# A change to a kernel

A Trainium2 kernel in Tile. Each change is traced through the code before it is run; then its result is given, and at the end why.

## The inputs

From the reference program:

~~~python
D_MODEL = 1024
BATCH = 1
SEQ = 256
DEPTH = 1
NSA_HEADS = 8
NSA_KV_GROUPS = 2
NSA_HEAD_DIM = 64
NSA_WIDTH = NSA_HEADS * NSA_HEAD_DIM
NSA_KV_WIDTH = NSA_KV_GROUPS * NSA_HEAD_DIM
CMP_LEN = 32
CMP_STRIDE = 16
CMP_HIDDEN = 256
SEL_BLOCK = 64
SEL_TOPN = 16
WINDOW = 512
Q_BLOCK = 128
ROPE_THETA = 500000.0
ROPE_DIM = NSA_HEAD_DIM // 4
RET_HEADS = 4
RET_QK_DIM = 128
RET_V_DIM = 256
RET_QK_WIDTH = RET_HEADS * RET_QK_DIM
RET_V_WIDTH = RET_HEADS * RET_V_DIM
RET_CHUNK = 128
RET_ROPE_BASE = 10000.0
RMS_EPS = 1e-6
GN_EPS = 1e-6
PROJ_SIZES = (
    NSA_WIDTH,
    NSA_KV_WIDTH,
    NSA_KV_WIDTH,
    NSA_KV_WIDTH,
    NSA_KV_WIDTH,
    NSA_KV_WIDTH,
    NSA_KV_WIDTH,
    NSA_HEADS * 3,
    NSA_WIDTH,
    RET_QK_WIDTH,
    RET_QK_WIDTH,
    RET_V_WIDTH,
    RET_V_WIDTH,
    D_MODEL,
    D_MODEL,
)
PROJ_TOTAL = sum(PROJ_SIZES)
N_MEM = 256
SSD_EXPAND = 2
D_INNER = SSD_EXPAND * D_MODEL
SSD_HEAD_DIM = 64
SSD_HEADS = D_INNER // SSD_HEAD_DIM
def setup_inputs(seed=0):
    out = dict(first_inputs(seed))
    for name, value in second_inputs(seed + 1).items():
        if name != "x":
            out[name + "_2"] = value
    return out
def setup_inputs(seed=0):
    import zlib
    import numpy as np
    out = dict(_drawn_inputs(seed))
    spreads = {}
    factors = {'b_nsa_gate': 3.271,
     'cmp_pe_k': 8.0,
     'cmp_pe_v': 6.053,
     'norm_mix_2': 2.699,
     'conv_b_2': 3.283,
     'ssd_norm_2': 3.26,
     'q_a_norm_2': 8.0,
     'kv_a_norm_2': 6.017,
     'norm_xattn_2': 8.0,
     'norm_mem_2': 8.0,
     'b_router_group_2': 29.56,
     'b_router_expert_2': 34.92,
     'norm_final_2': 7.885,
     'd_skip_2': 3.025,
     'norm_moe_2': 8.0}
    for name, (base, spread) in spreads.items():
        noise = np.random.default_rng([zlib.crc32(name.encode()), seed]).standard_normal(out[name].shape)
        drawn = base * np.exp(spread * noise) if base else spread * noise
        out[name] = jnp.asarray(drawn.astype(out[name].dtype))
    for name, factor in factors.items():
        out[name] = (out[name] * factor).astype(out[name].dtype)
    return out
~~~

## The kernel

This version passes the check below. Parts that the changes do not touch are left out, as marked.

~~~python
import math
from contextlib import ExitStack
import numpy as np
import concourse.bacc as bacc
import concourse.bass as bass
import concourse.tile as tile
from concourse import mybir
from concourse.bass_utils import run_bass_kernel_spmd
F32 = mybir.dt.float32
F32R = mybir.dt.float32r
I32 = mybir.dt.int32
AF = mybir.ActivationFunctionType
# ... lines 13 to 15 left out
P = 128
NEG = -1.0e30
EPS = 1e-6
NA, NB = 9, 9
# ... lines 20 to 22 left out
        self.at, self.parts, self.n = {}, [], 0
# ... lines 24 to 26 left out
        self.at[name] = (self.n, a.shape[1])
# ... lines 28 to 31 left out
def constants():
# ... lines 33 to 44 left out
    pos = np.arange(256, dtype=f)
    ninv = (f(1.0) / (f(500000.0) ** (np.arange(0, 16, 2, dtype=f) / f(16)))).astype(f)
    nang = (pos[:, None] * ninv[None, :]).astype(f)
    rinv = (f(1.0) / (f(10000.0) ** np.linspace(0.0, 1.0, 64, dtype=f))).astype(f)
    rang = (pos[:, None] * rinv[None, :]).astype(f)
# ... lines 50 to 63 left out
    c.add("iota32", np.tile(np.arange(32, dtype=f)[None, :], (P, 1)))
# ... lines 65 to 74 left out
def prepare(inp):
# ... lines 76 to 80 left out
    a["pos"] = g["positions"].reshape(2, P).T
# ... lines 82 to 141 left out
class K:
    def __init__(self, tc, t, at, dump=None):
        self.tc, self.nc, self.t, self.at = tc, tc.nc, t, at
# ... lines 145 to 149 left out
    def sb(self, tag, shape, dt=F32):
        return self.pools[tag].tile(shape, dt, tag=tag, name=self.nm(tag))
    def ps(self, tag, shape):
        return self.pools[tag].tile(shape, F32, tag=tag, name=self.nm(tag))
    def c(self, name, which="cst"):
        o, n = self.at[which][name]
        return self.tiles[which][:, o:o + n]
# ... lines 157 to 273 left out
    def rope(self, out, x, heads, half, cos, sin):
        nc = self.nc
        cb = cos[:, None, :].to_broadcast([P, heads, half])
        sb = sin[:, None, :].to_broadcast([P, heads, half])
        x1, x2 = x[:, :, 0:half], x[:, :, half:2 * half]
        t1 = self.sb("a2", [P, 2, heads, half])
        tt = nc.vector.tensor_tensor
        tt(t1[:, 0], x2, sb, OP.mult)
        tt(t1[:, 1], x1, sb, OP.mult)
        tt(out[:, :, 0:half], x1, cb, OP.mult)
        tt(out[:, :, half:2 * half], x2, cb, OP.mult)
        tt(out[:, :, 0:half], out[:, :, 0:half], t1[:, 0], OP.subtract)
        tt(out[:, :, half:2 * half], out[:, :, half:2 * half], t1[:, 1], OP.add)
    def softmax(self, ps, n, keys, scale, mask, factor=None):
        nc = self.nc
        s = self.sb("a2", [P, n, keys])
        p = self.sb("a2", [P, n, keys])
        st = self.sb("st", [P, 3, n])
        for i in range(n):
            nc.vector.tensor_tensor_reduce(out=s[:, i], in0=ps[:, i], in1=mask, scale=-scale, scalar=3.0e38,
                                           op0=OP.add, op1=OP.min, accum_out=st[:, 0, i:i + 1])
        for i in range(n):
            nc.scalar.activation(p[:, i], s[:, i], AF.Exp, bias=st[:, 0, i:i + 1], scale=-1.0,
                                 accum_out=st[:, 1, i:i + 1])
        nc.vector.reciprocal(st[:, 2], st[:, 1])
        if factor is not None:
            nc.vector.tensor_tensor(st[:, 2], st[:, 2], factor, OP.mult)
        for i in range(n):
            nc.vector.tensor_scalar(p[:, i], p[:, i], st[:, 2, i:i + 1], None, OP.mult)
        return p
    def turned(self, p, t, pt):
        nc = self.nc
        if t == 0:
            tp = self.ps("pb", [P, 2, P])
            for b in range(2):
                nc.tensor.transpose(tp[:, b], p[:, b], self.ident)
            nc.scalar.activation(pt[:, :, 0:P], tp, AF.Copy)
        else:
            tp = self.ps("pb", [P, 2, 256])
            for b in range(2):
                for kt in range(2):
                    nc.tensor.transpose(tp[:, b, kt * P:(kt + 1) * P], p[:, b, kt * P:(kt + 1) * P], self.ident)
            nc.scalar.activation(pt[:, :, P:384], tp, AF.Copy)
    def run(self):
        self.pools, self.tiles = {}, {}
        with ExitStack() as outer:
            self.run_in(outer)
    def run_in(self, outer):
        tc, nc, t = self.tc, self.nc, self.t
        def pool(tag, bufs, ctx=outer, **kw):
            self.pools[tag] = ctx.enter_context(tc.tile_pool(name=tag, bufs=bufs, **kw))
        pool("one", 1)
        one = self.pools["one"]
        self.x0 = one.tile([P, 2, 1024], F32, tag="x0", name="x0")
        for i in range(2):
            nc.sync.dma_start(out=self.x0[:, i], in_=t["x"][:, i * 1024:(i + 1) * 1024])
        self.ident = one.tile([P, P], F32, tag="ident", name="ident")
        nc.scalar.dma_start(out=self.ident, in_=t["ident"])
        for which in ("vec", "cst"):
            n = t[which].shape[1]
            self.tiles[which] = one.tile([P, n], F32, tag=which, name=which)
            nc.scalar.dma_start(out=self.tiles[which], in_=t[which])
        n = t["row"].shape[1]
        self.tiles["row"] = one.tile([P, n], F32, tag="row", name="row")
        nc.scalar.dma_start(out=self.tiles["row"], in_=t["row"][0].partition_broadcast(P))
        self.mhalf = one.tile([P, 8], F32, tag="mhalf", name="mhalf")
        nc.gpsimd.memset(self.mhalf, -0.5)
        pool("dram", 1, space=bass.MemoryType.DRAM)
        for tag, bufs in (("sm", 10), ("st", 6)):
            pool(tag, bufs)
        with ExitStack() as late, ExitStack() as ctx:
            pool("pa", 3, ctx, space=PSUM)
            pool("pb", 5, ctx, space=PSUM)
            for tag, bufs in (("w4", 5), ("hl", 4), ("a16", 2)):
                pool(tag, bufs, ctx)
            with ExitStack() as mid:
                for tag, bufs in (("a2", 9), ("a1", 6), ("a8", 7), ("a4", 9)):
                    pool(tag, bufs, mid, side="right")
                self.block1()
                self.block2()
            pool("wa", NA, late, side="right", reuse_waits="tile")
            self.weights = self.experts()
            self.ahead = []
            with ExitStack() as mid:
                for tag, bufs in (("a8", 4), ("a4", 2), ("a2", 2)):
# ... lines 359 to 365 stand in the diff
            self.moe()
    def block1(self):
        nc = self.nc
        x = [self.x0[:, 0], self.x0[:, 1]]
        hh = self.normed(x, self.c("gpre", "vec"))
        h = self.chunks(hh)
        ncos, nsin = (self.c(n).rearrange("p (t d) -> p t d", t=2) for n in ("ncos", "nsin"))
        kcv = self.sb("a4", [P, 2, 512])
        def ev_k(t, ps):
            nc.scalar.activation(kcv[:, t], ps, AF.Copy)
            self.rope(kcv[:, t, 0:384].rearrange("p (g d) -> p g d", g=6), ps[:, 0:384].rearrange("p (g d) -> p g d", g=6),
                      6, 8, ncos[:, t], nsin[:, t])
        vsw = self.sb("a2", [P, 2, 256])
        gate = self.sb("a1", [P, 2, 24])
        def ev_v(t, ps):
            nc.scalar.activation(vsw[:, t], ps[:, 0:256], AF.Copy)
            nc.vector.tensor_tensor(gate[:, t], ps[:, 256:280], self.c("bgate", "row"), OP.add)
            nc.scalar.activation(gate[:, t], gate[:, t], AF.Tanh, scale=0.5)
            nc.vector.tensor_scalar(gate[:, t], gate[:, t], 0.5, 0.5, OP.mult, OP.add)
        qn = self.sb("a4", [P, 2, 512])
        def ev_q(t, ps):
            nc.scalar.activation(qn[:, t], ps, AF.Copy)
            self.rope(qn[:, t].rearrange("p (h d) -> p h d", h=8), ps.rearrange("p (h d) -> p h d", h=8),
                      8, 8, ncos[:, t], nsin[:, t])
        s = {}
        zn = self.sb("a4", [P, 4, 256])
        def ev_zn(j, ps):
            tz = self.sb("a2", [P, 2, 256])
            nc.scalar.activation(tz, ps, AF.Tanh, scale=0.5)
            nc.vector.scalar_tensor_tensor(zn[:, 2 * j:2 * j + 2], tz, 1.0, ps, OP.add, OP.mult)
        rcos, rsin = (self.c(n).rearrange("p (t d) -> p t d", t=2) for n in ("rcos", "rsin"))
        qk = []
        def ev_r(i):
            def ev(t, ps):
                if t == 0:
                    qk.append(self.sb("a4", [P, 2, 512]))
                self.rope(qk[i][:, t].rearrange("p (h d) -> p h d", h=4), ps.rearrange("p (h d) -> p h d", h=4),
                          4, 64, rcos[:, t], rsin[:, t])
            return ev
        def ev_gate(key, jo):
            def ev(j, ps):
                if key not in s:
                    s[key] = self.sb("a8", [P, 8, 256])
                nc.scalar.activation(s[key][:, 4 * jo + 2 * j:4 * jo + 2 * j + 2], ps, AF.Tanh, scale=0.5)
            return ev
        def ev_vr(nt):
            def ev(t, ps):
                if "v" not in s:
                    s["v"] = self.sb("a8", [P, 2, 1024])
                nc.scalar.activation(s["v"][:, t, 512 * nt:512 * nt + 512], ps, AF.Copy)
            return ev
        def ev_zr(nt):
            def ev(t, ps):
                tz = self.sb("a2", [P, 512])
                nc.scalar.activation(tz, ps, AF.Tanh, scale=0.5)
                nc.vector.scalar_tensor_tensor(tz, tz, 1.0, ps, OP.add, OP.mult)
                o = s["og"][:, t, 512 * nt:512 * nt + 512]
                nc.vector.tensor_tensor(o, o, tz, OP.mult)
            return ev
        def early():
            yield from self.tokmaj("w1", 0, 4, 2, 512, h, ev_k)
            yield from self.tokmaj("w1b", 0, 4, 2, 280, h, ev_v)
            yield from self.tokmaj("w1", 4, 4, 2, 512, h, ev_q)
            yield from self.featmaj("w1", 8, 4, 2, h, ev_zn)
            for i in range(2):
                yield from self.tokmaj("w1", 12 + 4 * i, 4, 2, 512, h, ev_r(i))
            for nt in range(2):
                yield from self.tokmaj("w1", 20 + 4 * nt, 4, 2, 512, h, ev_vr(nt))
        def late():
            for key, i0 in (("ta", 36), ("tb", 44)):
                for jo in range(2):
                    yield from self.featmaj("w1", i0 + 4 * jo, 4, 2, h, ev_gate(key, jo))
        def last():
            for nt in range(2):
                yield from self.tokmaj("w1", 28 + 4 * nt, 4, 2, 512, h, ev_zr(nt))
        main = early()
        script, oT = self.nsa(kcv, qn, vsw, gate)
        self.weave(script, main)
        self.finish(main)
        self.dump("oT", oT)
# ... lines 446 to 524 left out
        T, at = [], []
# ... lines 526 to 643 left out
    def nsa(self, kcv, qn, vsw, gate):
# ... lines 645 to 717 left out
        def out(hh):
            def f():
# ... lines 720 to 734 left out
                for i in range(n):
                    for g in range(2):
                        sl, l, r = ops[g][i]
                        nc.tensor.matmul(po[64 * g:64 * g + 64, sl], l, r, start=(i == 0), stop=(i == n - 1))
                nc.vector.tensor_copy(oT[:, hh], po)
            return f
        flow = [(hh, g, t) for hh in range(4) for g in range(2) for t in range(2)]
# ... lines 742 to 756 left out
    def trig(self):
        nc, one = self.nc, self.pools["one"]
        pi = one.tile([P, 2], I32, tag="pi", name="pi")
        nc.scalar.dma_start(out=pi, in_=self.t["pos"])
        pf = one.tile([P, 2], F32, tag="pf", name="pf")
        nc.vector.tensor_copy(pf, pi)
        w = one.tile([P, 5, 2, 16], F32, tag="trig", name="trig")
# ... lines 764 to 781 left out
    def block2(self):
# ... lines 783 to 821 left out
        def tile_z(g):
            def f():
                z = s["z", g] = self.sb("a4", [P, 4, 256])
                def ev(j, ps):
                    th = self.sb("a2", [P, 2, 256])
                    nc.scalar.activation(th, ps, AF.Tanh, scale=0.5)
                    nc.vector.scalar_tensor_tensor(z[:, 2 * j:2 * j + 2], th, 1.0, ps, OP.add, OP.mult)
# ... lines 829 to 865 left out
        half = self.pools["one"].tile([P, 2, 16], F32, tag="half", name="half")
# ... lines 867 to 886 left out
    def steps(self, v):
        nc = self.nc
        keep = self.pools["one"].tile([P, 3, 64], F32, tag="steps", name="steps")
        m, a, an = (keep[:, i] for i in range(3))
# ... lines 891 to 920 left out
        def spill():
# ... lines 922 to 925 left out
            self.acum = self.pools["dram"].tile([64, P], F32, tag="acum", name="acum")
            nc.sync.dma_start(out=self.acum, in_=at)
        return [softplus, sums, spill]
    def conv(self, nt, u, blk, out):
# ... lines 930 to 932 left out
        def ev(j, ps):
            th = self.sb("a2", [P, 2, 256])
# ... lines 935 to 941 left out
            nc.scalar.activation(th, o, AF.Tanh, scale=0.5)
            nc.vector.scalar_tensor_tensor(o, th, 1.0, o, OP.add, OP.mult)
        return self.featmaj("w2", 4 * nt, 4, 2, u, ev)
    def mla(self, qan, ckn, kpe, steps):
# ... lines 946 to 1011 left out
        def out(hf, pr):
            def f():
                po = self.ps("pb", [P, 256])
                pt, v = s["pt", hf, pr], s["v"]
                for i, (sl, kt, pc) in enumerate(((slice(0, P), 0, slice(0, P)), (slice(P, 256), 0, slice(P, 256)),
                                                  (slice(P, 256), 1, slice(256, 384)))):
                    for b in range(2):
                        c = (8 * hf + 2 * pr + b) * 64
                        nc.tensor.matmul(po[64 * b:64 * b + 64, sl], v[:, kt, c:c + 64], pt[:, b, pc],
# ... lines 1021 to 1024 left out
        flow = [(hf, pr, t) for hf in range(2) for pr in range(4) for t in range(2)]
# ... lines 1026 to 1039 left out
    def ssd(self, g, s, dth, half, ys, need_z):
# ... lines 1041 to 1087 left out
        def outs(j):
            def f():
                xd, xe, dec, moff, xs = v["xd"], v["xe"], v["dec"], v["moff"], s["xs", g]
                po = self.ps("pb", [P, 2, 256])
                for b in range(2):
                    for i, (x, m, sl) in enumerate(((xd[:, 0], dec[0], slice(0, P)), (xd[:, 1], dec[1], slice(P, 256)),
                                                    (xe, moff, slice(P, 256)))):
                        for q in range(2):
                            hh = 4 * j + 2 * b + q
                            nc.tensor.matmul(po[64 * q:64 * q + 64, b, sl], x[:, hh * 64:hh * 64 + 64], m[:, hh],
# ... lines 1098 to 1140 left out
    def memory_keys(self):
        nc = self.nc
        self.mt = self.pools["dram"].tile([P, 2, 8, 256], F32, tag="mt", name="mt")
# ... lines 1144 to 1149 left out
        self.mk = self.pools["dram"].tile([P, 8, 256], F32, tag="mk", name="mk")
# ... lines 1151 to 1157 left out
    def cross(self):
        nc = self.nc
        vec = lambda n: self.c(n, "vec")
        self.wr = self.pools["one"].tile([P, 8, 36], F32, tag="wr", name="wr")
# ... lines 1162 to 1242 left out
    def moe(self):
        nc = self.nc
        x = self.x0
        self.fetch(NA + NB - len(self.ahead) - 1)
        th = self.sb("th", [P, 2, 1024], F32R)
        tl = self.sb("th", [P, 2, 1024], F32R)
        xn = self.sb("m8", [P, 2, 1024])
        tT = self.sb("m8", [P, 2, 8, P])
        wr = self.wr
        lg = self.sb("m1", [P, 2, 36])
# ... lines 1253 to 1270 left out
        for t in range(2):
            nc.scalar.activation(th[:, t], xn[:, t], AF.Copy)
        io = self.c("iota32")
        tt, ts, stt, red = nc.vector.tensor_tensor, nc.vector.tensor_scalar, nc.vector.scalar_tensor_tensor, nc.vector.tensor_reduce
        def first_max(v, n, mx, hot):
            red(out=mx, in_=v, axis=AX.X, op=OP.max)
            tt(hot, v, mx[:, :, None].to_broadcast([P, 2, n]), OP.is_equal)
            cand = self.sb("sm", [P, 2, n])
            idx = self.sb("sm", [P, 2])
            ib = io[:, None, 0:n].to_broadcast([P, 2, n])
            stt(cand, hot, -64.0, ib, OP.mult, OP.add)
            red(out=idx, in_=cand, axis=AX.X, op=OP.min)
            ts(idx, idx, 64.0, None, OP.add)
            tt(hot, ib, idx[:, :, None].to_broadcast([P, 2, n]), OP.is_equal)
        rt = self.sb("m1", [P, 256])
        o = [0]
        def tmp(*shape):
            n = int(np.prod(shape))
            a = rt[:, o[0]:o[0] + n]
            o[0] += n
            return a if len(shape) == 1 else a.rearrange("p (a b) -> p a b", a=shape[0])
        keep = self.sb("keep", [P, 3, 2, 32])
        cho, cmb, pos = (keep[:, i] for i in range(3))
        gmx, ghot = tmp(2), tmp(2, 4)
        first_max(lg[:, :, 0:4], 4, gmx, ghot)
        gb = ghot[:, :, :, None].to_broadcast([P, 2, 4, 8])
        em = self.sb("m1", [P, 2, 4, 8])
        tt(em, lg[:, :, 4:36].rearrange("p t (g e) -> p t g e", g=4), gb, OP.mult)
        ein = tmp(2, 8)
        red(out=ein, in_=em.rearrange("p t g e -> p t e g"), axis=AX.X, op=OP.add)
        m1, m2, h1, h2 = tmp(2), tmp(2), tmp(2, 8), tmp(2, 8)
        first_max(ein, 8, m1, h1)
        stt(ein, h1, -3.0e38, ein, OP.mult, OP.add)
        first_max(ein, 8, m2, h2)
        both, wgt = tmp(2, 8), tmp(2, 8)
        tt(both, h1, h2, OP.add)
        for t in range(2):
            tt(cho[:, t].rearrange("p (g e) -> p g e", g=4), gb[:, t], both[:, t:t + 1].to_broadcast([P, 4, 8]), OP.mult)
        pp = self.ps("pb", [P, 3, 32])
        nc.tensor.matmul(pp[:, 0], self.c("stri"), cho[:, 0], start=True, stop=True)
        nc.tensor.matmul(pp[:, 1], self.c("stri"), cho[:, 1], start=True, stop=False)
        nc.tensor.matmul(pp[:, 1], self.c("ones"), cho[:, 0], start=False, stop=True)
        for t in range(2):
            tt(tl[:, t], xn[:, t], th[:, t].bitcast(F32), OP.subtract)
        stt(pos, cho, -4096.0, pp[:, 0:2], OP.mult, OP.add)
        ts(pos, pos, 4096.0, None, OP.add)
        acc = [[self.ps("pa", [P, 512]) for _ in range(2)] for _ in range(2)]
        gain = self.c("norm_moe", "vec")
        for q in range(8):
            if q % 2 == 0:
                sel = self.sb("sl", [P, 2, 8, 32], F32R)
                for t in range(2):
                    es = slice(4 * q, 4 * q + 8)
                    tt(sel[:, t], pos[:, t, es][:, :, None].to_broadcast([P, 8, 32]), io[:, None, :].to_broadcast([P, 8, 32]),
                       OP.is_equal)
                xg = self.sb("m8", [P, 8, 256])
                for c in range(0, 8, 2):
                    ps = self.ps("pb", [P, 2, 256])
                    for b in range(2):
                        cs = slice((c + b) * P, (c + b + 1) * P)
                        for i, (src, t) in enumerate(((th, 0), (tl, 0), (th, 1), (tl, 1))):
                            nc.tensor.matmul(ps[:, b], src[:, t, cs], sel[:, t].rearrange("p e s -> p (e s)"),
                                             start=(i == 0), stop=(i == 3))
                    for b in range(2):
                        nc.scalar.activation(xg[:, c + b], ps[:, b], AF.Copy, scale=gain[:, c + b:c + b + 1])
            if q == 0:
                ge, gs, gw = tmp(2, 4), tmp(2), tmp(2)
                tt(ge, lg[:, :, 0:4], gmx[:, :, None].to_broadcast([P, 2, 4]), OP.subtract)
                nc.scalar.activation(ge, ge, AF.Exp)
                red(out=gs, in_=ge, axis=AX.X, op=OP.add)
                nc.vector.reciprocal(gw, gs)
                w1, w2 = tmp(2), tmp(2)
                tt(w2, m2, m1, OP.subtract)
                nc.scalar.activation(w2, w2, AF.Exp)
                ts(w1, w2, 1.0, None, OP.add)
                nc.vector.reciprocal(w1, w1)
                tt(w1, w1, gw, OP.mult)
                tt(w2, w2, w1, OP.mult)
                tt(h1, h1, w1[:, :, None].to_broadcast([P, 2, 8]), OP.mult)
                tt(h2, h2, w2[:, :, None].to_broadcast([P, 2, 8]), OP.mult)
                tt(wgt, h1, h2, OP.add)
                for t in range(2):
                    tt(cmb[:, t].rearrange("p (g e) -> p g e", g=4), gb[:, t], wgt[:, t:t + 1].to_broadcast([P, 4, 8]), OP.mult)
# ... lines 1354 to 1368 stand in the diff
                c = slice(512 * half, 512 * half + 512)
                self.sumsq(x[:, t, c], ss[:, half:half + 1], y[:, t, c])
            tt(ss[:, 0:1], ss[:, 0:1], ss[:, 1:2], OP.add)
            r = self.rstd(ss[:, 0:1], 1024)
            for half in range(2):
                c = slice(512 * half, 512 * half + 512)
                stt(y[:, t, c], x[:, t, c], r, nf[:, c], OP.mult, OP.mult)
                (nc.sync if half else nc.scalar).dma_start(out=self.t["out"][0, t * P:(t + 1) * P, c], in_=y[:, t, c])
    def experts(self):
        nc = self.nc
        n = 0
        for q in range(8):
            for i in range(3):
                w = []
                for e in range(4):
                    w.append(self.sb("wa" if n % (NA + NB) < NA else "wb", [P, 2048]))
                    n += 1
                    if i == 2 and q == 7:
                        continue
                    nc.sync.dma_start(out=w[e], in_=self.t["wgu"][2 * (4 * q + e) + i] if i < 2 else self.t["wdn"][4 * q + e])
                    yield w[e]
        for half in range(2):
            c = slice(512 * half, 512 * half + 512)
            for e in range(4):
                src = self.t["wdn"][28 + e].rearrange("p (k n) -> p k n", k=2)
                nc.sync.dma_start(out=w[e].rearrange("p (k n) -> p k n", k=2)[:, :, c], in_=src[:, :, c])
        yield from w
    def fetch(self, n=1):
        for _ in range(n):
            w = next(self.weights, None)
            if w is not None:
                self.ahead.append(w)
# ... lines 1401 to 1411 stand in the diff
            nc.tensor.matmul(ps, self.c("ones"), cho[:, t], start=(t == 0), stop=(t == 1))
        nc.vector.tensor_copy(cnt, ps)
        ts(ng, cnt, 32.0, None, OP.is_gt)
        for r in range(2, 8):
            stt(ng, cnt, 32.0 * r, ng, OP.is_gt, OP.add)
        nc.vector.tensor_copy(ca, ng)
        for d in (1, 2, 4, 8, 16):
            nc.vector.tensor_copy(cb[:, 0:d], ca[:, 0:d])
# ... lines 1420 to 1430 stand in the diff
            one = v[:, 3:5].rearrange("p a b -> p (a b)")
            ts(hot, ca, it, None, OP.is_gt)
            ts(j1, cx, it, None, OP.is_gt)
            tt(hot, hot, j1, OP.subtract)
            tt(j1, hot, io, OP.mult)
            red(out=one[:, 0:1], in_=j1, axis=AX.X, op=OP.add)
            nc.vector.tensor_copy(ints[:, 1], one[:, 0:1])
            e = nc.values_load(ints[0:1, 1, 0:1], engines=[mybir.EngineType.SP], min_val=0, max_val=31)
            wu = [self.sb("m8", [P, 4, 512]) for _ in range(2)]
            wd = self.sb("m8", [P, 2, 1024])
            gu = self.t["wgu"].rearrange("(e i) p n -> e i p n", i=2)
            for i in range(2):
                nc.sync.dma_start(out=wu[i].rearrange("p k n -> p (k n)"), in_=gu[bass.ds(e, 1), i].rearrange("o p n -> p (o n)"))
            nc.sync.dma_start(out=wd.rearrange("p k n -> p (k n)"), in_=self.t["wdn"][bass.ds(e, 1)].rearrange("o p n -> p (o n)"))
            tt(j1, hot, cx, OP.mult)
            red(out=one[:, 1:2], in_=j1, axis=AX.X, op=OP.add)
            tt(one[:, 1:2], it, one[:, 1:2], OP.subtract)
            ts(one[:, 1:2], one[:, 1:2], 1.0, 32.0, OP.add, OP.mult)
            sel = self.sb("m1", [P, 2, 32], F32R)
            for t in range(2):
                tt(j1, hot, pos[:, t], OP.mult)
                red(out=one[:, 2 + t:3 + t], in_=j1, axis=AX.X, op=OP.add)
                tt(j2, hot, cmb[:, t], OP.mult)
                red(out=one[:, 4 + t:5 + t], in_=j2, axis=AX.X, op=OP.add)
                tt(one[:, 2 + t:3 + t], one[:, 2 + t:3 + t], one[:, 1:2], OP.subtract)
                ts(sel[:, t], io, one[:, 2 + t:3 + t], None, OP.is_equal)
            nc.vector.tensor_scalar(it, it, 1.0, None, OP.add)
            ps = self.ps("pb", [P, 8, 32])
            for c in range(8):
                cs = slice(c * P, c * P + P)
                for i, (src, t) in enumerate(((th, 0), (tl, 0), (th, 1), (tl, 1))):
                    nc.tensor.matmul(ps[:, c], src[:, t, cs], sel[:, t], start=(i == 0), stop=(i == 3))
            xg = self.sb("m1", [P, 8, 32])
            tt(xg, ps, self.c("norm_moe", "vec")[:, :, None].to_broadcast([P, 8, 32]), OP.mult)
            pg = self.ps("pb", [32, 512])
            for k in range(8):
                nc.tensor.matmul(pg, xg[:, k], wu[k // 4][:, k % 4], start=(k == 0), stop=(k == 7))
            pw = self.ps("pb", [32, 2])
            s32 = sel.bitcast(F32)
            for t in range(2):
                nc.tensor.matmul(pw[:, 0:1], s32[:, t], one[:, 4 + t:5 + t], start=(t == 0), stop=(t == 1))
            cw = self.sb("sm", [32, 1])
            ts(cw, pw[:, 0:1], 0.5, None, OP.mult)
            a = self.sb("m1", [32, 256])
            nc.scalar.activation(a, pg[:, 0:256], AF.Tanh, scale=0.5)
            stt(a, a, 1.0, pg[:, 0:256], OP.add, OP.mult)
            stt(a, a, cw, pg[:, 256:512], OP.mult, OP.mult)
            pa = self.ps("pb", [P, 2, 32])
            for k in range(2):
                nc.tensor.transpose(pa[:, k], a[:, k * P:(k + 1) * P], self.ident[0:32, 0:32])
            aT = self.sb("m1", [P, 2, 32])
            nc.vector.tensor_copy(aT, pa)
            pT = self.ps("pb", [32, 256])
            for t in range(2):
                nc.tensor.transpose(pT[:, t * P:(t + 1) * P], s32[:, t], self.ident)
            sT = self.sb("m1", [32, 256])
            nc.vector.tensor_copy(sT, pT)
            for half in range(2):
                c = slice(512 * half, 512 * half + 512)
                py = self.ps("pb", [32, 512])
                for k in range(2):
                    nc.tensor.matmul(py, aT[:, k], wd[:, k, c], start=(k == 0), stop=(k == 1))
                y = self.sb("sl", [32, 512])
                nc.vector.tensor_copy(y, py)
                for t in range(2):
                    po = self.ps("pb", [P, 512])
                    nc.tensor.matmul(po, sT[:, t * P:(t + 1) * P], y, start=True, stop=True)
                    tt(self.x0[:, t, c], po, self.x0[:, t, c], OP.add)
    def quad(self, q, xg, sel, cmb, acc):
        nc = self.nc
        up = [self.slab().rearrange("p (k n) -> p k n", k=4) for _ in range(8)]
        dn = [self.slab().rearrange("p (k n) -> p k n", k=2) for _ in range(4)]
        s32 = sel.bitcast(F32).rearrange("p t e s -> p t (e s)")
        pw = self.ps("pb", [P, 4])
        for t in range(2):
            nc.tensor.matmul(pw, s32[:, t], cmb[:, t, 4 * q:4 * q + 4], start=(t == 0), stop=(t == 1))
        wj = self.sb("sm", [P, 4])
        cw = self.sb("sm", [P, 1])
        nc.vector.scalar_tensor_tensor(wj, pw, 0.5, self.c("quad"), OP.mult, OP.mult, accum_out=cw)
        pT = self.ps("pb", [P, 256])
        for t in range(2):
            nc.tensor.transpose(pT[:, t * P:(t + 1) * P], s32[:, t], self.ident)
        sT = self.sb("m1", [P, 256], F32R)
# ... lines 1514 to 1519 left out
        a = self.sb("m1", [P, 256])
# ... lines 1521 to 1526 left out
        aT = self.sb("m1", [P, 2, P])
        nc.vector.tensor_copy(aT, pa)
        y = self.sb("m8", [P, 2, 1024], F32R)
# ... lines 1530 to 1541 left out
def build(arrays, at, dumps=None, upto=None):
# ... lines 1543 to 1556 left out
    arrays, at = prepare(inputs)
# ... lines 1558 to 1560 left out
~~~

## The check

Each version is built for the chip and then run in the instruction-level simulator with its race detector on. The run must end, and the outputs must be finite and agree with the reference within bounds. A version can fail by a data race, a semaphore race, a deadlock, NaN or inf, wrong values, a read of memory that it has not written, or a refusal by the build. The simulator fills memory that was never written with NaN and refuses most reads of bytes that still belong to an earlier tile. Tile gives a tile its slot at its first write; tiles of one tag take their slots in the order in which the code first writes them, while other ready work may be reordered; a deadlock over slots is found when the kernel is built. The race detector takes semaphore waits and drains, with what follows from them, as order. Queue order serves between TensorE's matmuls and transposes, except in the row-tile case below; on another engine it does not order a compute instruction's write after an earlier compute instruction's read, whatever the distance. It also counts as data races, when nothing orders them, two engines on one PSUM bank and 32-partition quadrant, reads included; two matmuls from different row tiles of one tiling mode into one bank and quadrant; and two Pool instructions in which different Q7 cores both read or both write the same 16 partitions, the cores being counted from each operand's start partition. A wait on an engine's compute instruction covers its earlier compute instructions. Most reads of SBUF or PSUM bytes last written under another tensor's name are refused, padding included.

## Change 1, to the kernel above

~~~diff
--- before.py
+++ after.py
@@ -359,7 +359,7 @@
                     pool(tag, bufs, mid, reuse_waits="tile")
                 self.cross()
             ctx.close()
-            for tag, bufs in (("th", 2), ("m8", 3), ("keep", 1), ("m1", 10), ("sl", 2), ("wb", NB)):
+            for tag, bufs in (("th", 2), ("m8", 3), ("keep", 2), ("m1", 8), ("nf", 1), ("sl", 2), ("wb", NB)):
                 pool(tag, bufs, late, reuse_waits="tile")
             pool("pa", 4, late, space=PSUM, reuse_waits="tile")
             pool("pb", 4, late, space=PSUM, reuse_waits="tile")
@@ -1354,15 +1354,16 @@
                 self.dump("cmb", cmb)
             j = 4 * (q % 2)
             self.quad(q, xg[:, :, 32 * j:32 * j + P], sel[:, :, j:j + 4], cmb, acc)
-            if q == 3:
-                self.overflow(cho, pos, cmb, th, tl)
-        nf = self.sb("m8", [P, 1024])
+            if q == 0:
+                rounds = self.rounds(cho)
+        nf = self.sb("nf", [P, 1024])
         nc.scalar.dma_start(out=nf, in_=self.t["nfin"][0].partition_broadcast(P))
-        y = self.sb("m8", [P, 2, 1024])
         for half in range(2):
             c = slice(512 * half, 512 * half + 512)
             for t in range(2):
                 tt(x[:, t, c], acc[t][half], x[:, t, c], OP.add)
+        self.overflow(rounds, pos, cmb, th, tl)
+        y = self.sb("m8", [P, 2, 1024])
         for t in range(2):
             ss = self.sb("sm", [P, 2])
             for half in range(2):
@@ -1401,11 +1402,10 @@
     def slab(self):
         self.fetch()
         return self.ahead.pop(0)
-    def overflow(self, cho, pos, cmb, th, tl):
-        nc, tc = self.nc, self.tc
-        io = self.c("iota32")
-        tt, ts, stt, red = nc.vector.tensor_tensor, nc.vector.tensor_scalar, nc.vector.scalar_tensor_tensor, nc.vector.tensor_reduce
-        w = self.sb("m1", [P, 5, 32])
+    def rounds(self, cho):
+        nc = self.nc
+        tt, ts, stt = nc.vector.tensor_tensor, nc.vector.tensor_scalar, nc.vector.scalar_tensor_tensor
+        w = self.sb("keep", [P, 5, 32])
         cnt, ng, ca, cb, cx = (w[:, i] for i in range(5))
         ps = self.ps("pb", [P, 32])
         for t in range(2):
@@ -1420,11 +1420,16 @@
             tt(cb[:, d:], ca[:, d:], ca[:, :32 - d], OP.add)
             ca, cb = cb, ca
         tt(cx, ca, ng, OP.subtract)
-        ints = self.sb("m1", [P, 2, 1], I32)
+        ints = self.pools["one"].tile([P, 2, 1], I32, tag="ints", name="ints")
         nc.vector.tensor_copy(ints[:, 0], ca[:, 31:32])
-        it = self.sb("m1", [P, 1])
+        it = self.pools["one"].tile([P, 1], F32, tag="it", name="it")
         nc.vector.memset(it, 0.0)
-        rounds = nc.values_load(ints[0:1, 0, 0:1], min_val=0, max_val=15)
+        return nc.values_load(ints[0:1, 0, 0:1], min_val=0, max_val=15), ca, cx, ints, it
+    def overflow(self, more, pos, cmb, th, tl):
+        nc, tc = self.nc, self.tc
+        rounds, ca, cx, ints, it = more
+        io = self.c("iota32")
+        tt, ts, stt, red = nc.vector.tensor_tensor, nc.vector.tensor_scalar, nc.vector.scalar_tensor_tensor, nc.vector.tensor_reduce
         with tc.For_i(0, rounds):
             v = self.sb("m1", [P, 6, 32])
             hot, j1, j2 = v[:, 0], v[:, 1], v[:, 2]
~~~

### Trace

1. The hunks, in order.
 - Pools: `keep` 1 to 2 buffers, `m1` 10 to 8, a new tag `nf` with 1 buffer. `th`, `m8`, `sl`, `wb`, `pa` and `pb` keep their counts.
 - `moe`: the call at q == 3 goes. `rounds = self.rounds(cho)` follows quad 0. `nf` moves from `m8` to its own tag. The `acc` adds into `x` now come before `overflow`, and `y` is taken after it.
 - `overflow` is split. `rounds` builds `w` (now in `keep`), `cnt, ng, ca, cb, cx`, and one `pb` tile.
 - `ints` and `it` move from `m1` to pool `one`. `values_load` of the trip count moves to `rounds`. The results are passed on as a tuple and unpacked in `overflow`.

2. Slot sizes. The `keep` tile is 3·2·32·4 = 768 B, and `w` is 5·32·4 = 640 B, so it fits the 768 B slot. The largest printed `m1` tile is 256 floats, 1024 B. `nf` is 4096 B. The change is +768 − 2048 + 4096 = +2816 B, plus two padded small tiles in `one` (32 B each).

3. Does that overflow SBUF? The late pools that can be counted are:
 - `wa` 9·8192 = 73728 and `wb` 73728
 - `th` 16384, `m8` 24576
 - `keep` 1536, `m1` 8192, `nf` 4096, `sl` 4096
 
 These sum to 206336 B. `x0` adds 8192, giving 214528 B, and `ident` 512 gives 215040 B. That is above 208 KiB = 212992 B. The same sum for the passing code is 212224 B before `cst`, whose `stri` and `ones` alone are at least 1024 B wide together, so it too exceeds 212992 B. The limit for this build is therefore higher than 208 KiB; the active memory is 229376 B. `vec`, `row`, the rest of `cst`, `sm` and `st` are not fully printed, so the total cannot be formed. About 14 KB lies between 215040 and the active size. This stays a residual risk and is not a finding.

4. `keep` rotation. The first tile holds `cho, cmb, pos`, and `cmb` and `pos` are read in the loop, so it lives to the end. The second tile is `w`; `ca` and `cx` are read in the loop. Two live tiles meet two buffers and no third is requested. With one buffer this would have been a cycle. Count 2 closes it.

5. Is `m1` at 8 enough? In order: `lg`, `rt`, `em`, then quad 0's `sT`, `a`, `aT`. `lg` and `rt` are last read in the `if q == 0` block, which comes before `self.quad(0, ...)`. `em` is read once by `red`. Any `m1` tiles in lines 1253 to 1270 and inside `quad`'s gaps are not printed. The visible long-lived ones are two, leaving six. Formerly `w`, `ints` and `it` also held three `m1` slots during the loop. Now none does.

6. Loop body on `m1`: `v`, `sel`, `xg`, `a`, `aT`, `sT`. That is six tiles even if all are live. `v` is needed through `one[:, 4 + t]` in the `pw` matmul, and `sel` through the `pT` transposes. Six fit in eight, with nothing held from outside, so no slot cycle exists.

7. `m8`, three slots. In a quad the live tiles are `xg` (one per two quads) and `y`. After quad 7 both are finished by their matmuls. The loop then takes `wu[0]`, `wu[1]`, `wd`: exactly three. Would a tile be held across it? Formerly `nf` and `y` came after the loop. If `nf` had stayed in `m8` and been written before the loop, only two slots would remain for three tiles; it now sits in tag `nf`. `y = self.sb("m8", [P, 2, 1024])` is requested after `overflow` and first written by `sumsq` later. Closed.

8. `th`, two slots: `th` and `tl` are the only two and are read in the loop's gather matmuls. No further `th` tile is taken. `sl`: `sel` of quads 6 and 7 is done before the loop; loop `y` of [32, 512] is 2048 B, the same as 2·8·32·4. Two per trip, two slots.

9. PSUM: `pa` 4 and `pb` 4 banks make 8. `rounds` takes one `pb` tile [P, 32] after quad 0, copied to `cnt` at once. `acc` holds all four `pa` banks with open groups through quad 7. The count matmuls with `start=(t == 0)` clear bits only in their own bank; the Trainium skill's PSUM page limits a first matmul's clearing to its bank and the written quadrants. The `acc` sums keep their bits. Each loop `pb` tile is evacuated before later reuse, and the loop no longer runs inside open `acc` groups.

10. Counting by hand. `ca`, `cb` start as w[2], w[3]. For d = 1, 2, 4, 8, 16 there are five swaps, so `ca` ends at w[3] and `cb` at w[2]. `cx` is w[4] = `ca − ng`. The return carries the Python names after the swaps, so `ca` is the final scan. `cb[:, 0:d]` and `cb[:, d:]` together cover all 32 columns each pass. No unwritten element is read.

11. Is `cho` still intact after quad 0? It is slice 0 of `keep`; the q == 0 block writes only `cmb`, slice 1. `pos`, slice 2, is written before the loop over q. The inputs to `rounds` match what q == 3 saw.

12. Names. `rounds` uses `tt, ts, stt`, all defined there; neither `red` nor `io` occurs in its printed body. `overflow` redefines `io` and `red` and unpacks `rounds, ca, cx, ints, it`. The loop uses `hot, ca, it, cx, ints, pos, cmb, th, tl`, all bound. `self.rounds` stays a method, since the local in `moe` does not replace it.

13. `ints` and `it`. `ints[:, 0]` is written by VectorE before `values_load` reads partition 0. `ints[:, 1]` is written each trip before the SP load. `it` is memset to 0 and incremented once per trip after its reads. For a middle trip, say it = 2, `ca > 2` minus `cx > 2` marks the one expert whose interval holds 2. At the last trip, it = rounds − 1 still falls below `ca[31]`. With zero trips nothing reads `it` or `ints[:, 1]`. Both have their own tag in `one`, which stays open to the end; `wr` shows late allocations in that pool.

14. The early register load. The value is loaded on every engine after quad 0 and used at `For_i` after quad 7. Could an engine wait in a cycle? The load needs `ints`, which depends on `cho` and the count matmuls, not on any later weight DMA. SP may pause prefetch, but quad 0's slabs were issued earlier in program order. No cycle. `max_val=15` is unchanged.

15. Order on `x0`. The `acc` adds read PSUM and write `x[:, t, c]`, then loop trips add `po` into the same bytes on VectorE, then `sumsq` reads. Tile tracks each overlap. Each add has one PSUM tensor input, which VectorE allows. Sum order differs from before only by fp32 rounding. Formerly the loop added first; addition of all parts still happens once.

16. The `nf` DMA is issued on the scalar queue before the loop and read by `stt` after it. Can its completion be lost at the back-edge reset? The old form had prefetched weights issued on sync before its q == 3 loop and read by matmuls in quads 4 and on. The semaphores are generated by Tile, which tracks DMA queues, and the back edge starts with a drain. Nothing printed clears a pending wait by hand.

17. Weighing. No slot count is exceeded: `keep` 2 of 2, `m8` 3 of 3, `m1` 6 of 8. The riskiest new access is the loop's read of `ca` and `cx` long after `rounds`, closed by the second `keep` buffer. Next is the pre-loop `nf`, closed by its own tag. The leftovers are the unformed space total and the loop-crossing DMA. The forecast is a pass.

Verdict before the run: it passes the check (chance of passing: 83 in 100).

### Result

The version passed the check.

## Why change 1 passed

A near version deadlocked:

~~~text
DeadlockException: Deadlock detected!
Tile m8_1322_9173 (needed by I-9144, BassTileLoopBlock from kernel.py::1433) is waiting for a slot of tag 'm8' of pool 'm8' (bufs=3); only 1 of that tag's slots is held (by m8_1319_9137), but this control-flow block can't start until as many are free as its body uses.
If the tiles on a line above must be live at the same time, raise bufs= for their tag or give some of them another tag.
  line 1563, in kernel: nc = build(arrays, at)
  line 1552, in build: with tile.TileContext(nc) as tc:
~~~

From that version to this one:

~~~diff
--- before.py
+++ after.py
@@ -360,5 +360,5 @@
                 self.cross()
             ctx.close()
-            for tag, bufs in (("th", 2), ("m8", 3), ("keep", 2), ("m1", 10), ("sl", 2), ("wb", NB)):
+            for tag, bufs in (("th", 2), ("m8", 3), ("keep", 2), ("m1", 8), ("nf", 1), ("sl", 2), ("wb", NB)):
                 pool(tag, bufs, late, reuse_waits="tile")
             pool("pa", 4, late, space=PSUM, reuse_waits="tile")
@@ -1357,7 +1357,6 @@
             if q == 0:
                 rounds = self.rounds(cho)
-        nf = self.sb("m8", [P, 1024])
+        nf = self.sb("nf", [P, 1024])
         nc.scalar.dma_start(out=nf, in_=self.t["nfin"][0].partition_broadcast(P))
-        y = self.sb("m8", [P, 2, 1024])
         for half in range(2):
             c = slice(512 * half, 512 * half + 512)
@@ -1365,4 +1364,5 @@
                 tt(x[:, t, c], acc[t][half], x[:, t, c], OP.add)
         self.overflow(rounds, pos, cmb, th, tl)
+        y = self.sb("m8", [P, 2, 1024])
         for t in range(2):
             ss = self.sb("sm", [P, 2])
~~~

The overflow loop takes three `m8` tiles per trip: two in `wu = [self.sb("m8", [P, 4, 512]) for _ in range(2)]` and one `wd`. The tag has three slots, and the message states the rule: the block "can't start until as many are free as its body uses". No `m8` tile may therefore stay live across the loop.

`nf` is the one that could. Its DMA is written before `self.overflow(...)` and `stt(y[:, t, c], x[:, t, c], r, nf[:, c], ...)` reads it after. Here `nf = self.sb("nf", [P, 1024])`, with the pool entry `("nf", 1)`, keeps it out of `m8`.

The near version had `nf = self.sb("m8", [P, 1024])`. Its message reports one slot held, by `m8_1319_9137`, which is likely `nf`. Its release needs the read after the loop, and the loop needs that slot first.

`y` was also requested before the loop there. Its first printed uses come after the loop and a slot is given at the first write, which fits the single holder. Moving its `tile()` call is not what frees the slot; that move alone was not run.

In the kernel before change 1, both tiles came after the q == 3 loop, so neither was held across it.

The trace in hindsight. Step 7 decided it: three loop tiles in three `m8` slots, and with `nf` in `m8` "only two slots would remain for three tiles". The near version's message confirms this. Step 3's sums recount to 206336, 214528, 215040 and 212224 B; its open space doubt is settled for this build by the pass.

Step 17 puts `keep` first and `nf` second, yet `keep` had 2 buffers in the near version too, so `nf` carried the difference. Step 5 rests partly on left-out lines, step 7's `sumsq` write and step 9's `acc` groups likewise. Step 14's load "on every engine" and step 16's back-edge handling rest on the builder; the pass settles both for this check, not for the chip.

To carry over. When a load or a loop is moved so that a tile is written before a Tile loop and read after it, subtract that tile from its tag's slots and check that what remains covers the slots of the tag that the loop body uses. That is not every tile it requests: this body takes eleven `pb` tiles in turn through four slots.
